# A change to a kernel

A Trainium2 kernel in Tile. Each change is traced through the code before it is run; then its result is given, and at the end why.

## The inputs

From the reference program:

~~~python
D_MODEL = 1024
BATCH = 1
SEQ = 1024
DEPTH = 1
CHUNK = 64
Q_BLOCK = 128
ATT_HEADS = 8
HEAD_DIM = 64
ATT_WIDTH = ATT_HEADS * HEAD_DIM
LRU_WIDTH = D_MODEL - ATT_WIDTH
LRU_BLOCKS = 8
LRU_BLOCK_DIM = LRU_WIDTH // LRU_BLOCKS
CONV_WIDTH = 4
LRU_C = 8.0
D_FF = -(-8 * D_MODEL // (3 * 256)) * 256
IN_WIDTH = 3 * ATT_WIDTH + ATT_HEADS + 2 * LRU_WIDTH
NORM_EPS = 1e-6
kernel_name = "hymba_fox_rglru_swiglu_layer"
_drawn_inputs = setup_inputs
def setup_inputs(seed: int = 0) -> dict:
    key = jax.random.key(seed)
    ks = jax.random.split(key, 20)
    f32 = jnp.float32
    nrm = lambda k, shape, s: jax.random.normal(k, shape, f32) * s
    x = jax.random.normal(ks[0], (BATCH, SEQ, D_MODEL), f32)
    norm1_g = 1.0 + nrm(ks[1], (DEPTH, D_MODEL), 0.02)
    w_in = nrm(ks[2], (DEPTH, D_MODEL, IN_WIDTH), D_MODEL ** -0.5)
    q_norm_g = 1.0 + nrm(ks[3], (DEPTH, HEAD_DIM), 0.02)
    k_norm_g = 1.0 + nrm(ks[4], (DEPTH, HEAD_DIM), 0.02)
    b_f = 2.0 + nrm(ks[5], (DEPTH, ATT_HEADS), 0.5)
    conv_w = nrm(ks[6], (DEPTH, CONV_WIDTH, LRU_WIDTH), CONV_WIDTH ** -0.5)
    conv_b = nrm(ks[7], (DEPTH, LRU_WIDTH), 0.01)
    w_a = nrm(ks[8], (DEPTH, LRU_BLOCKS, LRU_BLOCK_DIM, LRU_BLOCK_DIM), LRU_BLOCK_DIM ** -0.5)
    b_a = nrm(ks[9], (DEPTH, LRU_WIDTH), 0.01)
    w_x = nrm(ks[10], (DEPTH, LRU_BLOCKS, LRU_BLOCK_DIM, LRU_BLOCK_DIM), LRU_BLOCK_DIM ** -0.5)
    b_x = nrm(ks[11], (DEPTH, LRU_WIDTH), 0.01)
    ac = jax.random.uniform(ks[12], (DEPTH, LRU_WIDTH), f32, 0.9, 0.999)
    a0 = ac ** (1.0 / LRU_C)
    lam = jnp.log(a0) - jnp.log1p(-a0)
    attn_out_g = 1.0 + nrm(ks[13], (DEPTH, ATT_WIDTH), 0.02)
    lru_out_g = 1.0 + nrm(ks[14], (DEPTH, LRU_WIDTH), 0.02)
    w_out = nrm(ks[15], (DEPTH, D_MODEL, D_MODEL), D_MODEL ** -0.5)
    norm2_g = 1.0 + nrm(ks[16], (DEPTH, D_MODEL), 0.02)
    w_gate = nrm(ks[17], (DEPTH, D_MODEL, D_FF), D_MODEL ** -0.5)
    w_up = nrm(ks[18], (DEPTH, D_MODEL, D_FF), D_MODEL ** -0.5)
    w_down = nrm(ks[19], (DEPTH, D_FF, D_MODEL), D_FF ** -0.5)
    return {"x": x, "norm1_g": norm1_g, "w_in": w_in, "q_norm_g": q_norm_g,
            "k_norm_g": k_norm_g, "b_f": b_f, "conv_w": conv_w, "conv_b": conv_b,
            "w_a": w_a, "b_a": b_a, "w_x": w_x, "b_x": b_x, "lam": lam,
            "attn_out_g": attn_out_g, "lru_out_g": lru_out_g, "w_out": w_out,
            "norm2_g": norm2_g, "w_gate": w_gate, "w_up": w_up, "w_down": w_down}
def setup_inputs(seed=0):
    import zlib
    import numpy as np
    out = dict(_drawn_inputs(seed))
    spreads = {}
    factors = {'q_norm_g': 5.483,
     'k_norm_g': 6.994,
     'b_a': 21.635,
     'b_x': 8.0,
     'attn_out_g': 58.458,
     'lru_out_g': 66.734,
     'norm2_g': 14.359}
    for name, (base, spread) in spreads.items():
        noise = np.random.default_rng([zlib.crc32(name.encode()), seed]).standard_normal(out[name].shape)
        drawn = base * np.exp(spread * noise) if base else spread * noise
        out[name] = jnp.asarray(drawn.astype(out[name].dtype))
    for name, factor in factors.items():
        out[name] = (out[name] * factor).astype(out[name].dtype)
    return out
~~~

## The kernel

This version passes the check below. Parts that the changes do not touch are left out, as marked.

~~~python
import math
from contextlib import ExitStack
import concourse.bass as bass
import concourse.tile as tile
from concourse import mybir
from concourse.masks import make_identity
from concourse._compat import with_exitstack
F32 = mybir.dt.float32
F32R = mybir.dt.float32r
BF16 = mybir.dt.bfloat16
I32 = mybir.dt.int32
AF = mybir.ActivationFunctionType
# ... lines 13 to 16 left out
P = 128
S = 1024
D = 1024
H = 8
HD = 64
AW = 512
FF = 2816
NB = S // P
# ... lines 25 to 29 left out
def hymba_layer(ctx: ExitStack, tc: tile.TileContext, x, norm1_g, w_in, q_norm_g, k_norm_g, b_f,
# ... lines 31 to 36 left out
    cp = ctx.enter_context(tc.tile_pool(name="cp", bufs=1))
    sl = ctx.enter_context(tc.tile_pool(name="sl", bufs=1))
    dr = ctx.enter_context(tc.tile_pool(name="dr", bufs=1, space=DRAM))
    psp = ctx.enter_context(tc.tile_pool(name="psp", bufs=1, space=PSUM))
    def slot(tag, name, dt=F32, shape=(P, 1024)):
        return sl.tile(list(shape), dt, tag=tag, name=name)
    def big(tag, name, shape=(P, 4, 1024)):
        return sl.tile(list(shape), F32R, tag=tag, name=name)
    BANKS = {"st": 3, "o": 2, "mx": 2, "tr": 1}
    A4, B4 = ("st", "st", "st", "tr"), ("o", "o", "mx", "mx")
    def bank(tag, name):
        return psp.tile([P, 512], F32, tag=tag, name=name, bufs=BANKS[tag])
# ... lines 49 to 52 left out
    def split(src, h, l, gain=None):
        if gain is None:
            act.copy(out=h, in_=src)
            dve.tensor_sub(out=l, in0=src, in1=f32(h))
        else:
            act.activation(out=h, in_=src, func=AF.Copy, scale=gain)
            dve.scalar_tensor_tensor(out=l, in0=src, scalar=gain, in1=f32(h), op0=ALU.mult, op1=ALU.subtract)
# ... lines 60 to 71 left out
    def hs(half):
        return slice(half * 512, (half + 1) * 512)
    xt = [None] * NB
# ... lines 75 to 85 left out
    for half in range(2):
        pe.matmul(gps[half], ones1[0:1, :], grow[0:1, hs(half)], start=True, stop=True)
# ... lines 88 to 97 left out
    bft = cp.tile([P, H], F32, name="bft")
    nlc = cp.tile([P, 4], F32, name="nlc")
    rsR = cp.tile([P, NB], F32, name="rsR")
    rsA = cp.tile([P, NB], F32, name="rsA")
    ss1 = cp.tile([P, NB], F32, name="ss1")
    rs1 = cp.tile([P, NB], F32, name="rs1")
    ss2 = cp.tile([P, NB], F32, name="ss2")
    rs2 = cp.tile([P, NB], F32, name="rs2")
    fz = cp.tile([P, H, NB], F32, name="fz")
    Ag, Lg, CW, CB, BA, BX, LM, QG, KG = 0, 4, 8, 24, 28, 32, 36, 40, 41
    def col(i):
        return vcol[:, i:i + 1]
    fd = dr.tile([2, H, S], F32, name="fd")
    rd = dr.tile([H, S], F32, name="rd")
    x1d = dr.tile([S, D], F32, name="x1d")
    def small_constants():
# ... lines 114 to 118 left out
        for r0, n, src in ((Ag, 4, attn_out_g), (Lg, 4, lru_out_g), (CB, 4, conv_b), (BA, 4, b_a), (BX, 4, b_x), (LM, 4, lam)):
            sp.dma_start(out=vrow[r0:r0 + n, :], in_=src[0].rearrange("(t p) -> t p", p=P))
        sp.dma_start(out=vrow[CW:CW + 16, :], in_=conv_w[0].rearrange("j (t p) -> (j t) p", p=P))
        for r0, src in ((QG, q_norm_g), (KG, k_norm_g)):
            for o in range(2):
                sp.dma_start(out=vrow[r0:r0 + 1, o * HD:(o + 1) * HD], in_=src[0:1, :])
        sp.dma_start(out=bft, in_=b_f[0:1, :].broadcast_to([P, H]))
# ... lines 126 to 128 left out
        dve.tensor_scalar(out=vcol[:, QG:QG + 1], in0=vcol[:, QG:QG + 1], scalar1=1.0 / math.sqrt(HD), scalar2=None, op0=ALU.mult)
        lm = vcol[:, LM:LM + 4]
# ... lines 131 to 133 left out
        dve.scalar_tensor_tensor(out=e4, in0=lm, scalar=-1.0, in1=lm, op0=ALU.mult, op1=ALU.max)
        act.activation(out=e4, in_=e4, func=AF.Exp, scale=-1.0)
# ... lines 136 to 139 left out
        dve.tensor_scalar(out=d4, in0=lm, scalar1=-1.0, scalar2=0.0, op0=ALU.mult, op1=ALU.max)
# ... lines 141 to 151 left out
    def transposed_split(xn, b, dst):
        for kg in range(2):
            ps = any_bank(f"tp{b}_{kg}")
            for j in range(4):
                kc = kg * 4 + j
                pe.transpose(ps[:, j * P:(j + 1) * P], xn[:, kc * P:(kc + 1) * P], ident)
            h, l = dst(b, kg)
            split(ps.rearrange("p (k t) -> p k t", k=4), h, l)
# ... lines 160 to 162 left out
    hT = [(lambda kc: hA[:, kc], lambda kc: hB[kc // 4][:, kc % 4]),
          (lambda kc: hC[:, kc], lambda kc: hD[kc // 4][:, kc % 4])]
    def norm1_block(b):
        xn = slot("r%d" % (b % 2), f"xn{b}")
        act.activation(out=xn, in_=xt[b], func=AF.Square, accum_out=ss1[:, b:b + 1])
        rstd(rs1[:, b:b + 1], ss1[:, b:b + 1], D, neghalf[:, 0:1])
        if b == 0:
            for half in range(2):
                dve.scalar_tensor_tensor(out=xn[:, hs(half)], in0=xt[b][:, hs(half)], scalar=rs1[:, b:b + 1], in1=gps[half], op0=ALU.mult, op1=ALU.mult)
            for half in range(2):
                act.copy(out=gbc[:, hs(half)], in_=gps[half])
        else:
            dve.scalar_tensor_tensor(out=xn, in0=xt[b], scalar=rs1[:, b:b + 1], in1=gbc, op0=ALU.mult, op1=ALU.mult)
        ts = slice((b % 4) * P, (b % 4 + 1) * P)
        def dst(b, kg):
            if b < 4:
                return hA[:, kg * 4:kg * 4 + 4, ts], hB[kg][:, :, ts]
            return hC[:, kg * 4:kg * 4 + 4, ts], hD[kg][:, :, ts]
        transposed_split(xn, b, dst)
    VW = 65
    KA, QA, KB, QB = range(4)
    sets = [None, None]
    QM = [None, None]
    stage = {}
# ... lines 187 to 203 stand in the diff
        rows = slice(o * HD, (o + 1) * HD)
        for dst, src in ((QM[o][:HD, :], "qh"), (kbs[h % 3][:HD, :], "kh")):
            sp.dma_start(out=f32(dst), in_=f32(stage[src][rows, :]))
        sp.dma_start(out=f32(kbs[h % 3][65:67, :]), in_=fd[:, h, :])
    def load_rest(h):
        o, s = h % 2, sets[h % 2]
        rows = slice(o * HD, (o + 1) * HD)
        for dst, src in ((s[:HD, QA, :], "qh"), (s[:HD, KA, :], "kh"), (s[:HD, QB, :], "ql"), (s[HD:, KA, :], "kl"),
                         (s[HD:, QA, :], "qh")):
            sp.dma_start(out=f32(dst), in_=f32(stage[src][rows, :]))
    def max_steps(h):
        s, qm, kb = sets[h % 2], QM[h % 2], kbs[h % 3]
        nm = cp.tile([P, 16], F32, tag="nm", name=f"nm{h}", bufs=2)
        steps = []
        def mk_step(qb):
            def step():
                n = qb + 1
                for ch, (j0, j1) in enumerate([(0, min(n, 4))] + ([(4, n)] if n > 4 else [])):
                    nk = (j1 - j0) * P
                    ps = bank("mx", f"mx{h}_{qb}_{ch}")
                    w = max(nk, 256)
                    diag = j1 == n
                    pe.matmul(ps[:, :w], qm[:67, qb * P:(qb + 1) * P], kb[:67, j0 * P:j0 * P + w], start=True, stop=not diag)
                    if diag:
                        pe.matmul(ps[:, nk - P:nk], identb, mq, start=False, stop=True)
                    dve.tensor_reduce(out=nm[:, ch * 8 + qb:ch * 8 + qb + 1], in_=ps[:, :nk], axis=AX.X, op=ALU.max, negate=True)
            return step
        def rows(half):
            def step():
                if half:
                    dve.tensor_tensor(out=nm[:, 4:8], in0=nm[:, 4:8], in1=nm[:, 12:16], op=ALU.min)
                ps = bank("mx", f"mt{h}{half}")
                pe.transpose(ps[:4, :P], nm[:, 4 * half:4 * half + 4], ident)
                mr = cp.tile([4, P], F32R, tag="mr", name=f"mr{h}{half}", bufs=4)
# ... lines 238 to 248 stand in the diff
        rstd_newton(dst[:, b0:b1], ps[:, b0:b1], n, b1 - b0)
    with tc.tile_pool(name="pp", bufs=1) as pp:
        CH = {"g0": (2056, 256), "g1": (2312, 256), "x0": (1544, 256), "x1": (1800, 256), "k0": (512, 256), "k1": (768, 256),
              "q0": (0, 256), "q1": (256, 256), "v0": (1024, 256), "v1": (1280, 256)}
        ORDER = ["g0", "g1", "x0", "x1", "v0", "v1", "k0", "k1", "q0", "q1"]
        W = {}
        def load_w(c):
            c0, n = CH[c]
            q = []
            for kk in range(4):
                if c == "g1":
                    raw = slot("x%d" % kk, f"wr{c}_{kk}", F32, (P, 2, 264))
                elif c == "g0" and kk == 3:
                    raw = slot("s3", f"wr{c}_{kk}", F32, (P, 2, 264))
                else:
                    raw = pp.tile([P, 2, 264], F32, tag="wr", name=f"wr{c}_{kk}", bufs=3)
                rows = w_in[0, kk * 256:(kk + 1) * 256, :].rearrange("(k p) c -> p k c", p=P)
                sp.dma_start(out=raw[:, :, :n], in_=rows[:, :, c0:c0 + n])
                if c == "k0":
                    sp.dma_start(out=raw[:, :, 256:264], in_=rows[:, :, 1536:1544])
# ... lines 269 to 272 left out
                else:
                    h = pp.tile([P, 2, 264], F32R, tag="wh", name=f"wh{c}_{kk}", bufs=6)
                    l = pp.tile([P, 2, 264], F32R, tag="wl", name=f"wl{c}_{kk}", bufs=6)
                with tc.high_priority(offset=0 if c == "g0" else None):
                    split(raw[:, :, :w], h[:, :, :w], l[:, :, :w])
                q.append((h, l))
# ... lines 279 to 283 left out
        def proj_A(c, groups, evac, hooks=()):
            ps = [any_bank(f"pa{c}{t2}{t0}") for t2, t0, n in groups]
            for kc in range(KC):
                h, l = W[c][kc // 2]
                for g, (t2, t0, n) in enumerate(groups):
                    wh = h[:, kc % 2, t2 * P:(t2 + 1) * P]
                    wl = l[:, kc % 2, t2 * P:(t2 + 1) * P]
                    ts = slice(t0 % 512, t0 % 512 + n)
                    xh, xl = (f(kc)[:, ts] for f in hT[t0 // 512])
                    for m, (a, r) in enumerate(((wh, xh), (wh, xl), (wl, xh))):
                        pe.matmul(ps[g][:, :n], a, r, start=(kc == 0 and m == 0), stop=(kc == KC - 1 and m == 2))
                if kc % 2 and hooks:
                    hooks[kc // 2]()
            for g, (t2, t0, n) in enumerate(groups):
                evac(ps[g][:, :n], t2, slice(t0, t0 + n))
        def proj_B(c, blocks, n, evac, *tags, hooks=()):
            ps = [any_bank(f"pb{c}{b}", *tags) for b in blocks]
            for kc in range(KC):
                h, l = W[c][kc // 2]
                wh, wl = h[:, kc % 2, :n], l[:, kc % 2, :n]
                for g, b in enumerate(blocks):
                    ts = slice((b % 4) * P, (b % 4 + 1) * P)
                    xh, xl = hT[b // 4][0](kc)[:, ts], hT[b // 4][1](kc)[:, ts]
                    for m, (a, r) in enumerate(((xh, wh), (xl, wh), (xh, wl))):
                        pe.matmul(ps[g][:, :n], a, r, start=(kc == 0 and m == 0), stop=(kc == KC - 1 and m == 2))
                if kc % 2 and hooks:
                    hooks[kc // 2]()
# ... lines 311 to 318 left out
        for b in range(4, NB):
# ... lines 320 to 322 left out
            def f(ps, t2, ts):
                act.activation(out=G[2 * c + t2][:, ts], in_=ps, func=AF.Gelu_apprx_tanh)
            return f
        for pr in range(4):
            for c in (0, 1):
                proj_A("g%d" % c, [(0, pr * 256, 256), (1, pr * 256, 256)], evac_g(c))
                if pr < 3:
                    norm1_block(2 * pr + 2 + c)
            if pr == 1:
# ... lines 332 to 337 left out
        for g, src in ((0, w_a), (1, w_x)):
            for o in range(2):
                sp.dma_start(out=wgr[o * HD:(o + 1) * HD, g, :, o * HD:(o + 1) * HD],
                             in_=src[0].rearrange("(t two) d e -> two d t e", two=2)[o])
        split(wgr, wgh, wgl)
        sqR = cp.tile([P, S], F32, tag="sqacc", name="sqR")
# ... lines 344 to 347 left out
            def f(ps, t2, ts):
                act.copy(out=xr[2 * c + t2][:, ts], in_=ps)
            return f
        xcs = {}
        def lru_conv(t):
            xc = slot(("x0", "k0", "x0", "k2")[t], f"xc{t}")
            act.activation(out=xc, in_=xr[t], func=AF.Identity, scale=col(CW + 12 + t), bias=col(CB + t))
            for d in (1, 2, 3):
                dve.scalar_tensor_tensor(out=xc[:, d:], in0=xr[t][:, :S - d], scalar=col(CW + 4 * (3 - d) + t), in1=xc[:, d:], op0=ALU.mult, op1=ALU.add)
            xs = [slot(tag, f"xs{t}{half}", F32R, (P, 2, 512)) for half, tag in enumerate(("x1", "r%d" % t))]
            for half in range(2):
                split(xc[:, hs(half)], xs[half][:, 0], xs[half][:, 1])
            xcs[t] = xc, xs
        def lru_gates(t):
# ... lines 362 to 365 left out
            def piece(half, g, dst, bias):
                def f():
                    ps = bank(("tr", "mx")[g], f"lg{t}{half}{g}")
                    for m, (a, v) in enumerate(((wgh, 0), (wgh, 1), (wgl, 0))):
                        pe.matmul(ps, a[:, g, t, :], xss[half][:, v], start=(m == 0), stop=(m == 2))
                    act.activation(out=dst[:, hs(half)], in_=ps, func=AF.Sigmoid, bias=col(bias + t))
                return f
            return [piece(half, g, dst, bias) for half in range(2) for g, (dst, bias) in enumerate(((r, BA), (i, BX)))]
        def lru(t):
            xc, xss, r, i = xcs[t]
            e = pp.tile([P, S], F32, tag="sq", name=f"e{t}")
            w = slot("r%d" % t, f"w{t}")
            act.activation(out=e, in_=r, func=AF.Exp, scale=n2lc[:, t:t + 1], bias=lnhalf)
            act.activation(out=r, in_=r, func=AF.Tanh, scale=nlc[:, t:t + 1])
# ... lines 380 to 383 left out
            act.activation(out=r, in_=r, func=AF.Sqrt, scale=4.0)
# ... lines 385 to 389 left out
            if t == 0:
                act.activation(out=sqR, in_=r, func=AF.Square)
            else:
                act.activation(out=i, in_=r, func=AF.Square)
# ... lines 394 to 396 left out
            split(r, rech[t], recl[t], gain=col(Lg + t))
# ... lines 398 to 402 left out
            def f(ps, b):
                act.copy(out=vn[c][b // 4][:, b % 4, :], in_=ps[:, :256])
            return f
        def evac_qk(c, dst, nm):
            def f(ps, b):
                act.copy(out=dst[c][b // 4][:, b % 4, :], in_=ps[:, :256])
                if nm == "k" and c == 0:
                    act.copy(out=fz[:, :, b], in_=ps[:, 256:264])
                if b % 4 == 3:
                    o = dst[c][b // 4].rearrange("p b (h d) -> p (b h) d", d=HD)
                    if (nm, c, b) == ("q", 1, 7):
                        sq = cp.tile([P, 16, HD], F32, tag="sqacc", name="sqlast")
                    else:
                        sq = pp.tile([P, 16, HD], F32, tag="sq", name=f"sq{nm}{c}{b}")
                    act.activation(out=sq, in_=o, func=AF.Square)
                    rs = cp.tile([P, 16], F32, tag="rs", name=f"rs{nm}{c}{b}", bufs=2)
                    dve.reduce_sum(out=rs, in_=sq, axis=AX.X)
                    rstd_newton(rs, rs, HD, 16)
                    dve.tensor_mul(out=o, in0=o, in1=rs.unsqueeze(2).broadcast_to([P, 16, HD]))
            return f
        def alloc(dst, c, tag):
            for half in range(2):
                dst[c][half] = slot("%s%d" % (tag, 2 * c + half), f"{tag}n{c}{half}", F32, (P, 4, 256))
        def proj_vkq(c, dst, evac, n=256, mid=None, hooks=(), late=None):
            next_w(c)
            alloc(dst, int(c[1]), c[0])
            proj_B(c, range(4), n, evac, hooks=hooks)
            if c == "q1":
# ... lines 431 to 437 stand in the diff
                if mid:
                    mid()
                proj_B(c, range(4, NB), n, evac)
                if late:
                    late()
        def log_f():
            dve.tensor_add(out=fz, in0=fz, in1=bft.unsqueeze(2).broadcast_to([P, H, NB]))
            z = fz.rearrange("p h b -> p (h b)")
            ft_ = cp.tile([P, 64], F32, name="ft_")
            fe = cp.tile([P, 64], F32, name="fe")
            fp = cp.tile([P, 64], F32, name="fp")
            dve.scalar_tensor_tensor(out=ft_, in0=z, scalar=-1.0, in1=z, op0=ALU.mult, op1=ALU.max)
            act.activation(out=ft_, in_=ft_, func=AF.Tanh, scale=0.5)
            dve.tensor_scalar(out=fe, in0=ft_, scalar1=3.0, scalar2=None, op0=ALU.add)
# ... lines 452 to 458 left out
        def log_f2():
# ... lines 460 to 462 left out
            pool.memset(one8[:H], 1.0)
            for half in range(2):
                ps = bank("tr", f"fT{half}")
                for b in range(4):
                    pe.transpose(ps[:H, b * P:(b + 1) * P], fe.rearrange("p (h b) -> p b h", b=NB)[:, half * 4 + b, :], ident)
                dve.tensor_copy(out=nlf[:H, hs(half)], in_=ps[:H, :])
            nF = slot("x2", "nF")
            dve.tensor_tensor_scan(out=nF[:H], data0=one8[:H], data1=nlf[:H], initial=0.0, op0=ALU.mult, op1=ALU.add)
            Fh = slot("x3", "Fh", F32R)
            Fl = slot("x0", "Fl", F32R)
            split(nF[:H], Fh[:H], Fl[:H])
            sp.dma_start(out=fd[0], in_=f32(Fh[:H]))
            sp.dma_start(out=fd[1], in_=f32(Fl[:H]))
# ... lines 476 to 482 left out
        lru_conv(1)
        lru(0)
        proj_A("x1", [(1, 0, 512), (1, 512, 512)], evac_x(1))
        def lru_mid(t):
            def f():
                if t < 3:
                    lru_conv(t + 1)
                lru(t)
            return f
        for t, (c, dst, ev, n) in enumerate((("v0", vn, evac_v(0), 256), ("v1", vn, evac_v(1), 256), ("k0", kn, evac_qk(0, kn, "k"), 264))):
            proj_vkq(c, dst, ev, n, mid=lru_mid(t + 1), hooks=lru_gates(t + 1))
        fes = [None]
        def f1():
# ... lines 496 to 502 stand in the diff
            QM[0], QM[1] = qms[:, 0, :], qms[:, 1, :]
            for n in (KB, QB):
                pool.memset(f32(sets[0][64:67, n, :]), 1.0)
            pool.memset(f32(qms[64:67, 0:2, :]), 1.0)
            pool.memset(f32(qms[64:65, 0:2, :]), 0.0)
            kbs[0] = sets[0][:, KB, :]
            load_max(0)
            load_rest(0)
        proj_vkq("q1", qn, evac_qk(1, qn, "q"), mid=first_head)
    sets[1] = big("hC", "set1")
    for n in (KB, QB):
        pool.memset(f32(sets[1][64:67, n, :]), 1.0)
    kbs[1] = sets[1][:, KB, :]
    load_max(1)
# ... lines 517 to 519 left out
    atth = [None] * 4
    attl = [None] * 4
    az_stack = ExitStack()
    az = az_stack.enter_context(tc.tile_pool(name="az", bufs=1))
    kb2 = az.tile([P, S], F32R, name="kb2")
# ... lines 525 to 527 left out
    for i in range(2):
        vh = az.tile([P, NB + 1, VW], F32R, name=f"vh{i}")
        vl = az.tile([P, NB + 1, VW], F32R, name=f"vl{i}")
        for t_, c_ in ((vh, 1.0), (vl, 0.0)):
            pool.memset(f32(t_[:, :, HD:VW]), c_)
            pool.memset(f32(t_[:, NB, :HD]), 0.0)
        vsets.append((vh, vl))
    sqA = cp.tile([P, S], F32, tag="sqacc", name="sqA")
    def vprep(h):
        c, cc = h // 4, (h % 4) * HD
        vh, vl = vsets[h % 2]
        for half in range(2):
            src = vn[c][half][:, :, cc:cc + HD]
            h_, l_ = vh[:, half * 4:half * 4 + 4, :HD], vl[:, half * 4:half * 4 + 4, :HD]
            act.copy(out=h_, in_=src)
            pool.tensor_sub(out=l_, in0=src, in1=f32(h_))
    attr = [None] * 4
    dqs = [None] * 4
    nring = [0]
    def att_steps(h):
# ... lines 548 to 553 left out
        def mk_step(half, j):
            jmax = 4 * half + 3
            def scores():
                off = max(j - 4 * half, 0) * P
                m0 = off
                if off == 3 * P:
                    off = 2 * P
                qs = half * 512 + off
                N = 512 - off
                ps = bank("st", f"st{h}_{half}_{j}")
                diag = j >= 4 * half
                pe.matmul(ps[:, off:], s[:, KA, j * P:(j + 1) * P], s[:, QA, qs:qs + N], start=True, stop=False)
                pe.matmul(ps[:, off:], kb[:67, j * P:(j + 1) * P], s[:67, QB, qs:qs + N], start=False, stop=not diag)
                if diag:
                    pe.matmul(ps[:, off:m0 + P], identb, mk[:, 2 * P - (m0 + P - off):], start=False, stop=True)
                pt = az.tile([P, 512], F32, tag="pt", name=f"pt{h}_{half}_{j}", bufs=3)
                i = nring[0] % 4
# ... lines 571 to 577 stand in the diff
                dve.tensor_sub(out=pl[:, off:], in0=pt[:, off:], in1=f32(ph[:, off:]))
                state[half, j] = (off, ph, pl)
            def pv():
                off, ph, pl = state[half, j]
                if j == 0:
                    state[half] = bank("o", f"o{h}_{half}")
                ot = state[half]
                for m, (a, r) in enumerate(((vhf, ph), (vlf, ph), (vhf, pl))):
# ... lines 586 to 592 stand in the diff
                    if h == 7:
                        finish_half(half, oe)
                        return
                    sp.dma_start(out=attr[p][o * HD:(o + 1) * HD, hs(half)], in_=oe[:HD, :])
# ... lines 597 to 614 stand in the diff
        dve.reciprocal(out=dq, in_=dq)
        sp.dma_start(out=rd[2 * p + o0:2 * p + o1, :].rearrange("o (f p i) -> p (o f) i", f=2, i=4), in_=dq)
        rb = az.tile([P, S], F32, tag="rb", name=f"rb{p}")
# ... lines 618 to 626 stand in the diff
            attl[3] = slot("k3", "attl3", F32R)
        ps = bank("mx", f"den{half}")
        for j in range(4):
            pe.matmul(ps[:, j:j + 1], oe[HD:VW, j * P:(j + 1) * P], ones1[HD:VW, 0:1], start=True, stop=True)
        rc = dqs[3][:, 2 + half, :]
        dve.reciprocal(out=rc, in_=ps[:, :4])
        ps = bank("mx", f"rec{half}")
        for j in range(4):
# ... lines 635 to 644 stand in the diff
        for k2 in (0, 2):
            raw = az.tile([P, 2, 256], F32, tag="wor", name=f"wor{c4}{k2}", bufs=2)
            sp.dma_start(out=raw, in_=w_out[0, (4 + k2) * P:(6 + k2) * P, c4 * 256:(c4 + 1) * 256].rearrange("(k p) c -> p k c", p=P))
            split(raw, t[:, 0, k2:k2 + 2, :], t[:, 1, k2:k2 + 2, :])
        wr_tile[0] = t
    def fill_unit(c4, b):
        cs = slice(c4 * 256, (c4 + 1) * 256)
        xp = az.tile([P, 256], F32, tag="xp", name=f"xp{c4}{b}", bufs=2)
        sp.dma_start(out=xp, in_=x[0, b * P:(b + 1) * P, cs])
        ps = bank("tr", f"fl{c4}{b}")
        t, n = wr_tile[0], 0
        for kc in range(4):
            ah, al = rech[kc][:, b * P:(b + 1) * P], recl[kc][:, b * P:(b + 1) * P]
            for a, r in ((ah, t[:, 0, kc, :]), (al, t[:, 0, kc, :]), (ah, t[:, 1, kc, :])):
                pe.matmul(ps[:, :256], a, r, start=(n == 0), stop=(n == 11))
                n += 1
        dve.scalar_tensor_tensor(out=xp, in0=ps[:, :256], scalar=rsR[:, b:b + 1], in1=xp, op0=ALU.mult, op1=ALU.add)
        sp.dma_start(out=x1d[b * P:(b + 1) * P, cs], in_=xp)
    fills = []
    for c4 in range(4):
        fills.append(lambda c4=c4: fill_load(c4))
# ... lines 666 to 674 stand in the diff
            if kc == 0:
                wr_tile[1] = big("hA", "wah")
            woa.append((wr_tile[1][:, kc, :], slot("x%d" % kc, f"wal{kc}", F32R)))
        h, l = woa[kc]
# ... lines 679 to 700 stand in the diff
            sc()
            pend.append(pv)
            if len(pend) > LAG[h]:
                pend.pop(0)()
            while ne < len(extra) and (ne + 1) * RATE[h] <= (i + 1) * len(extra):
                extra[ne]()
                ne += 1
            while fills and nf * len(steps) < (i + 1) * FILL[h]:
                fills.pop(0)()
                nf += 1
        if h + 2 < H:
            load_rest(h + 2)
        if h == 6:
            while fills:
                fills.pop(0)()
# ... lines 716 to 721 left out
    def mm_out(groups):
        for kc in range(4):
            wh, wl = woa[kc]
            for ps, b, half in groups:
                bh, bl = atth[kc][:, b * P:(b + 1) * P], attl[kc][:, b * P:(b + 1) * P]
                for m, (a, r) in enumerate(((bh, wh), (bl, wh), (bh, wl))):
                    pe.matmul(ps, a, r[:, hs(half)], start=(kc == 0 and m == 0), stop=(kc == 3 and m == 2))
    az_stack.close()
    NPR = NFT // 2
    gz = ctx.enter_context(tc.tile_pool(name="gz", bufs=1))
# ... lines 732 to 747 left out
    def load_raw(nm, n):
        src = w_gate if nm == "g" else w_up
        for j in range(2):
            raw = slot("v%d" % (2 * (nm == "u") + j), f"{nm}raw{n}{j}", F32, (P, 4, 256))
            sp.dma_start(out=raw, in_=src[0, j * 512:(j + 1) * 512, n * 256:(n + 1) * 256].rearrange("(k p) c -> p k c", p=P))
# ... lines 753 to 755 left out
    def op_tiles(name):
        return (gz.tile([P, 4, P], F32R, tag="ah", name=name + "h", bufs=7),
                gz.tile([P, 4, P], F32R, tag="al", name=name + "l", bufs=7))
    def make_op(src, name):
        h, l = op_tiles(name)
        split(src, h, l)
        return h, l
    gd = dr.tile([NFT, P, S], F32, name="gd")
# ... lines 764 to 766 left out
    def spill(n, i):
        f, g = 2 * n + i, gts[n][i]
        sp.dma_start(out=gd[f], in_=g)
        if f < ND:
            s3 = tz.tile([P, 512], F32, tag="s3", name=f"s3_{f}", bufs=2)
            dve.tensor_sub(out=s3, in0=g[:, :512], in1=g[:, 512:])
            sp.dma_start(out=sd[f], in_=s3)
    def product(ps, ops, bb, first, last):
        ah, al = ops
        m = 0
        for k in range(4):
            for a, b in ((ah, bb[0]), (ah, bb[1]), (al, bb[0])):
                pe.matmul(ps, a[:, k, :], chunk(b, k), start=first and m == 0, stop=last and m == 11)
                m += 1
    def classic(nm, i, half, ops):
# ... lines 782 to 784 left out
        g = gts[0][i][:, hs(half)]
# ... lines 786 to 791 left out
        for nm in "gu":
            for j in range(2):
                ops0[nm, i, j] = make_op(blk(nm, i, j), f"c{nm}{i}{j}")
    with tc.tile_pool(name="nz", bufs=1) as nz:
        g2 = nz.tile([P, D], F32, name="g2")
        sp.dma_start(out=g2, in_=norm2_g[0:1, :].broadcast_to([P, D]))
        for b in range(4, NB):
            sp.dma_start(out=x1[b], in_=x1d[b * P:(b + 1) * P, :])
        x2d = dr.tile([S, D], F32, name="x2d")
        def norm2_block(b):
            xn = nz.tile([P, D], F32, tag="xn", name=f"x2n{b}", bufs=1)
            act.activation(out=xn, in_=x1[b], func=AF.Square, accum_out=ss2[:, b:b + 1])
# ... lines 804 to 806 left out
            for kg in range(4):
                ps = any_bank(f"t2{b}{kg}", A4)
                for j in range(2):
                    kc = kg * 2 + j
                    pe.transpose(ps[:, j * P:(j + 1) * P], xn[:, kc * P:(kc + 1) * P], ident)
                h, l = (t[kg % 2][:, :, ts] for t in B[kg // 2, b // 4])
                split(ps[:, :256].rearrange("p (k t) -> p k t", k=2), h, l)
        for b0, nb in ((0, 2), (2, 1), (3, 1), (4, 1), (5, 1), (6, 1), (7, 1)):
            groups = [(any_bank(f"wa{b}{half}", B4), b, half) for b in range(b0, b0 + nb) for half in range(2)]
            mm_out(groups)
            if b0 in (0, 3):
                sumsq_to_rstd(sqA, rsA, AW, bank("tr", f"ssA{b0}"), *((0, 4) if b0 == 0 else (4, 8)))
            for ps, b, half in groups:
                dve.scalar_tensor_tensor(out=x1[b][:, hs(half)], in0=ps, scalar=rsA[:, b:b + 1], in1=x1[b][:, hs(half)], op0=ALU.mult, op1=ALU.add)
# ... lines 821 to 830 left out
        seq = ("o1 g00 N7 tc0 t30 rw t31 g10 t32 g11 tc1 g01 u00 tc2 t33 mk0 u01 mk1 "
               "mk2 sp0 tc3 t41 t43 t42 mk3 u10 mk4 s33 t40 u11 s32 sp1 s30 s31 mk5 mk6").split()
# ... lines 833 to 836 left out
    tz = ctx.enter_context(tc.tile_pool(name="tz", bufs=1))
    def temp(name):
        return tz.tile([P, 512], F32, tag="sf", name=name, bufs=4)
    ND = NFT // 2
    TD = {"T1": 0, "T3": 1, "T4": 2, "T2": 3}
# ... lines 842 to 844 left out
    def load_wd(f):
        wds[f] = wd = tz.tile([P, 4, 512], F32, tag="wd", name=f"wd{f}", bufs=1)
        for i in range(2):
            rows = slice((ND * i + f) * P, (ND * i + f + 1) * P)
            sp.dma_start(out=wd[:, 2 * i:2 * i + 2, :], in_=w_down[0, rows, :].rearrange("p (j c) -> p j c", j=2))
# ... lines 850 to 869 left out
    def t_chain(k):
# ... lines 871 to 873 left out
        split(t1, *ck(T1, k))
        if k % 2 == 0:
            sums["4"] = cp.tile([P, S], F32, tag="sqacc", name=f"t4_{k}")
        t4 = sums["4"][:, hs(k % 2)]
        minus_sum(pool, ck(B21, k), t2, t4)
        split(t2, *ck(T2, k))
        sums[4, k] = t4
    def t_4(k):
        split(sums[4, k], *ck(T4, k))
    def t_3(k):
        if k % 2 == 0:
            sums["3"] = slot(("x2", "x3")[k // 2], f"t3_{k}")
        t3 = sums["3"][:, hs(k % 2)]
        minus(pool, ck(B22, k), ck(B12, k), t3)
        sums[3, k] = t3
    def split_3(k):
        split(sums[3, k], *ck(T3, k))
    class Step:
        def __init__(self, nm, n):
            self.nm, self.n, self.ops, self.S = nm, n, {}, None
        def sums(self):
# ... lines 895 to 897 left out
            s1, s2, s3, s4_ = (s4(temp(f"S{i}{nm}{n}")) for i in range(1, 5))
# ... lines 899 to 902 left out
            self.S = s1, s2, s3, s4_
        def make(self, i):
# ... lines 905 to 907 left out
            src = (lambda: blk(nm, 0, 0), lambda: blk(nm, 0, 1), lambda: self.S[1], lambda: self.S[0],
                   lambda: self.S[3], lambda: self.S[2], lambda: blk(nm, 1, 1))[i]()
            self.ops[i] = make_op(src, f"a{nm}{self.n}{i}")
        def run(self, after):
# ... lines 912 to 918 left out
            G = {(i, j): gts[n][i][:, hs(j)] for i in range(2) for j in range(2)}
# ... lines 920 to 951 left out
    for q in seq[i7 + 1:]:
# ... lines 953 to 956 left out
        elif q == "rw":
            load_raw("g", 1)
            load_raw("u", 1)
            steps = [Step(nm, n) for n in range(1, NPR) for nm in "gu"]
        elif q[:2] == "mk":
            steps[0].make(int(q[2]))
# ... lines 963 to 966 left out
    held = {}
# ... lines 968 to 977 left out
    def load_d(nm, k0, pl):
        held[nm, k0] = pl
        i, j = int(nm[1]) - 1, int(nm[-1]) - 1
        while pl:
# ... lines 982 to 985 left out
            if nm in TD:
                src = td[k0:k0 + m, :, TD[nm], :].rearrange("f p c -> p f c")
            elif nm == "S3":
                src = sd[k0:k0 + m].rearrange("f p t -> p f t")
            elif nm[0] == "A":
                f0 = ND * j + k0
                src = gd[f0:f0 + m, :, hs(i)].rearrange("f p t -> p f t")
            else:
                f0 = ND * i + k0
                src = w_down[0, f0 * P:(f0 + m) * P, hs(j)].rearrange("(f p) c -> p f c", p=P)
            sp.dma_start(out=u[:, m0:m0 + m, :], in_=src)
# ... lines 997 to 1006 left out
        if nm not in SUMS:
            return raw[nm, k]
        if (nm, k) not in sum_d:
# ... lines 1010 to 1018 left out
    def operand(n, i):
        if n < len(dsteps):
            h, l = (t.rearrange("p k c -> p (k c)") for t in op_tiles(f"d{n}{i}"))
            split(src_d[n][i], h, l)
            ops_d[n, i] = h, l
    x2t = {}
    def load_x2(i, j, pl):
        x2t[i, j] = pl
        for b in range(4):
            sp.dma_start(out=at(pl, b), in_=x2d[(4 * i + b) * P:(4 * i + b + 1) * P, hs(j)])
    def write(i, j, b, src):
        sp.dma_start(out=out[0, (4 * i + b) * P:(4 * i + b + 1) * P, hs(j)], in_=src)
# ... lines 1031 to 1056 left out
    for k, st in enumerate(steps):
        def after(i):
# ... lines 1059 to 1063 left out
            if k + 1 < len(steps):
                steps[k + 1].make(i)
# ... lines 1066 to 1098 left out
    for n, (nm, a_, b_, pos) in enumerate(dsteps):
# ... lines 1100 to 1106 left out
        for to, k0, of, m0 in NEXT.get((nm, pos), ()):
# ... lines 1108 to 1145 left out
        (ah, al), (bh, bl) = ops_d.pop((n, 0)), ops_d.pop((n, 1))
# ... lines 1147 to 1163 left out
def kernel(**inputs):
# ... lines 1165 to 1171 left out
    for name in _INS:
        a = _np.ascontiguousarray(inputs[name])
        arrays[f"in_{name}_dram"] = a
        args.append(nc.dram_tensor(f"in_{name}_dram", a.shape, _mybir.dt.from_np(a.dtype), kind="ExternalInput").ap())
    for i, (shape, dtype) in enumerate(_OUTS):
        dt = _mybir.dt.from_np(_np.dtype(dtype))
        args.append(nc.dram_tensor(f"out_{i}_dram", shape, dt, kind="ExternalOutput").ap())
# ... lines 1179 to 1182 left out
~~~

## The check

Each version is built for the chip and then run in the instruction-level simulator with its race detector on. The run must end, and the outputs must be finite and agree with the reference within bounds. A version can fail by a data race, a semaphore race, a deadlock, NaN or inf, wrong values, a read of memory that it has not written, or a refusal by the build. The simulator fills memory that was never written with NaN and refuses most reads of bytes that still belong to an earlier tile. Tile gives a tile its slot at its first write; tiles of one tag take their slots in the order in which the code first writes them, while other ready work may be reordered; a deadlock over slots is found when the kernel is built.

## Change 1, to the kernel above

~~~diff
--- before.py
+++ after.py
@@ -187,17 +187,21 @@
     qn = [[None] * 2 for _ in range(2)]
     kn = [[None] * 2 for _ in range(2)]
     vn = [[None] * 2 for _ in range(2)]
-    def prep(p):
+    def prep_steps(p):
         c, cc = p // 2, (p % 2) * P
+        steps = []
         for nm, src, g, th, tl in (("k", kn, KG, "x0", "x1"), ("q", qn, QG, "x2", "x3")):
-            h = slot(th, f"{nm}h{p}", F32R)
-            l = slot(tl, f"{nm}l{p}", F32R)
-            for half in range(2):
+            def piece(half, nm=nm, src=src, g=g, th=th, tl=tl):
+                if half == 0:
+                    stage[nm + "h"] = slot(th, f"{nm}h{p}", F32R)
+                    stage[nm + "l"] = slot(tl, f"{nm}l{p}", F32R)
+                h, l = stage[nm + "h"], stage[nm + "l"]
                 ps = bank("st" if p == 0 and half else "tr", f"tr{p}{nm}{half}")
                 for b in range(4):
                     pe.transpose(ps[:, b * P:(b + 1) * P], src[c][half][:, b, cc:cc + P], ident)
                 split(ps, h[:, hs(half)], l[:, hs(half)], gain=col(g))
-            stage[nm + "h"], stage[nm + "l"] = h, l
+            steps += [lambda half=half, f=piece: f(half) for half in range(2)]
+        return steps
     kbs = [None] * 3
     def load_max(h):
         p, o = h // 2, h % 2
@@ -238,11 +242,8 @@
                 act.copy(out=mr, in_=ps[:4, :P])
                 sp.dma_start(out=f32(s[64:65, QB, hs(half)]), in_=f32(mr))
             return step
-        for half in range(2):
-            for qb in range(4 * half, 4 * half + 4):
-                steps.append(mk_step(qb))
-            steps.append(rows(half))
-        return steps
+        m = [mk_step(qb) for qb in range(NB)]
+        return m[:5] + [rows(0)] + m[5:], rows(1)
     def sumsq_to_rstd(sq, dst, n, ps, b0=0, b1=NB):
         for b in range(b0, b1):
             pe.matmul(ps[:, b:b + 1], sq[:, b * P:(b + 1) * P], ones1[:, 0:1], start=True, stop=True)
@@ -431,7 +432,8 @@
                 mid()
                 sumsq_to_rstd(sqR, rsR, AW, bank("tr", "ssR"))
                 proj_B(c, (4, 5), n, evac, ("st", "st", "o", "o"))
-                for s in max_steps(0):
+                first, last_row = max_steps(0)
+                for s in first + [last_row]:
                     s()
                 proj_B(c, (6, 7), n, evac, ("st", "st", "o", "o"))
             else:
@@ -496,7 +498,8 @@
             fes[0] = log_f()
         proj_vkq("k1", kn, evac_qk(1, kn, "k"), mid=f1)
         proj_vkq("q0", qn, evac_qk(0, qn, "q"), mid=log_f2)
-        prep(0)
+        for f in prep_steps(0):
+            f()
         def first_head():
             sets[0] = big("hA", "set0")
             qms = big("hB", "qms", (P, 2, 1024))
@@ -571,7 +574,7 @@
                 nring[0] += 1
                 ph, pl = ringh[:, i, :], ringl[:, i, :]
                 act.activation(out=pt[:, off:], in_=ps[:, off:], func=AF.Exp)
-                if nring[0] % 2:
+                if nring[0] % 4:
                     act.copy(out=ph[:, off:], in_=pt[:, off:])
                 else:
                     dve.tensor_copy(out=ph[:, off:], in_=pt[:, off:])
@@ -586,7 +589,7 @@
                     pe.matmul(ot[:, off:], a[:, j * VW:j * VW + P], r[:, off:], start=(j == 0 and m == 0), stop=(j == jmax and m == 2))
                 if j == jmax:
                     if o == 0 and half == 0:
-                        attr[p] = az.tile([P, S], F32, tag="attr", name=f"attr{p}")
+                        attr[p] = az.tile([P, S], F32, tag="attr", name=f"attr{p}", bufs=2)
                         dqs[p] = cp.tile([P, 4, 4], F32, tag="dq", name=f"dq{p}", bufs=2)
                     oe = az.tile([VW, 512], F32, tag="oe", name=f"oe{h}{half}", bufs=2)
                     act.copy(out=oe, in_=ot[:VW, :])
@@ -597,18 +600,24 @@
                     sp.dma_start(out=dqs[p][:, 2 * o + half, :], in_=oe[HD:VW, :])
             return scores, pv
         return [mk_step(half, j) for half in range(2) for j in range(4 * half + 4)]
-    def finish_pair(p):
-        rb = spread(p, (0, 1))
+    def finish_steps(p):
         a = attr[p]
-        atth[p] = slot("q%d" % p, f"atth{p}", F32R)
-        attl[p] = slot("k%d" % p, f"attl{p}", F32R)
-        pool.tensor_mul(out=a, in0=a, in1=rb)
-        split(a, atth[p], attl[p], gain=col(Ag + p))
-        if p == 0:
-            act.activation(out=sqA, in_=a, func=AF.Square)
-        else:
-            act.activation(out=rb, in_=a, func=AF.Square)
-            pool.tensor_add(out=sqA, in0=sqA, in1=rb)
+        u = {}
+        def start():
+            u["rb"] = spread(p, (0, 1))
+            atth[p] = slot("q%d" % p, f"atth{p}", F32R)
+            attl[p] = slot("k%d" % p, f"attl{p}", F32R)
+        def scale(half):
+            dve.tensor_mul(out=a[:, hs(half)], in0=a[:, hs(half)], in1=u["rb"][:, hs(half)])
+        def parts(half):
+            split(a[:, hs(half)], atth[p][:, hs(half)], attl[p][:, hs(half)], gain=col(Ag + p))
+        def square(half):
+            if p == 0:
+                act.activation(out=sqA[:, hs(half)], in_=a[:, hs(half)], func=AF.Square)
+            else:
+                act.activation(out=u["rb"][:, hs(half)], in_=a[:, hs(half)], func=AF.Square)
+                dve.tensor_add(out=sqA[:, hs(half)], in0=sqA[:, hs(half)], in1=u["rb"][:, hs(half)])
+        return [start] + [lambda f=f, half=half: f(half) for f in (scale, parts, square) for half in range(2)]
     def spread(p, heads):
         o0, o1 = heads[0], heads[-1] + 1
         dq = dqs[p][:, 2 * o0:2 * o1, :]
@@ -618,9 +627,11 @@
         for o in heads:
             sp.dma_start(out=rb[o * HD:(o + 1) * HD, :], in_=rd[2 * p + o:2 * p + o + 1, :].broadcast_to([HD, S]))
         return rb
-    def finish_6():
-        rb = spread(3, (0,))
-        pool.tensor_mul(out=attr[3][:HD, :], in0=attr[3][:HD, :], in1=rb[:HD, :])
+    rb6 = []
+    def finish_6a():
+        rb6.append(spread(3, (0,)))
+    def finish_6b():
+        dve.tensor_mul(out=attr[3][:HD, :], in0=attr[3][:HD, :], in1=rb6[0][:HD, :])
     def finish_half(half, oe):
         if atth[3] is None:
             atth[3] = slot("q3", "atth3", F32R)
@@ -635,10 +646,10 @@
             pe.matmul(ps[:HD, j * P:(j + 1) * P], rc[:, j:j + 1].broadcast_to([P, HD]), ident, start=True, stop=True)
         a = attr[3]
         dve.tensor_mul(out=a[HD:, hs(half)], in0=oe[:HD, :], in1=ps[:HD, :])
-        rb = az.tile([P, S], F32, tag="rb", name=f"rbl{half}")
+        rb = az.tile([P, 512], F32, tag="rbl", name=f"rbl{half}", bufs=1)
         split(a[:, hs(half)], atth[3][:, hs(half)], attl[3][:, hs(half)], gain=col(Ag + 3))
-        act.activation(out=rb[:, 512:], in_=a[:, hs(half)], func=AF.Square)
-        dve.tensor_add(out=sqA[:, hs(half)], in0=sqA[:, hs(half)], in1=rb[:, 512:])
+        act.activation(out=rb, in_=a[:, hs(half)], func=AF.Square)
+        dve.tensor_add(out=sqA[:, hs(half)], in0=sqA[:, hs(half)], in1=rb)
     wr_tile = [None, None]
     def fill_load(c4):
         t = big("hF", f"worec{c4}", (P, 2, 4, 256))
@@ -666,9 +677,7 @@
         fills += [lambda c4=c4, b=b: fill_unit(c4, b) for b in range(NB)]
     FILL = (4, 8, 4, 6, 6, 1, 3, 9)
     LAG = (3, 3, 2, 3, 2, 3, 3, 2)
-    RATE = (9, 12, 10, 10, 8, 9, 9, 12)
-    VP = (1, 3, 10, 6, 5, 6, 6, 1)
-    FIN = (3, 11, 10, 11, 8, 7, 3, 2)
+    RATE = (9, 12, 12, 10, 12, 9, 11, 12)
     woa = []
     def load_wa(kc, half):
         if half == 0:
@@ -679,22 +688,32 @@
         raw = az.tile([P, 512], F32, tag="wor", name=f"woa{kc}{half}", bufs=2)
         sp.dma_start(out=raw, in_=w_out[0, kc * P:(kc + 1) * P, hs(half)])
         split(raw, h[:, hs(half)], l[:, hs(half)])
+    rest_row = []
+    def others(h):
+        row = [rest_row.pop()] if rest_row else []
+        if h == 7:
+            wa = [lambda kc=kc, half=half: load_wa(kc, half) for kc in range(4) for half in range(2)]
+            return row + [finish_6a] + wa[:1] + [finish_6b] + wa[1:]
+        m, last_row = max_steps(h + 1)
+        rest_row.append(last_row)
+        v = [lambda: vprep(h + 1)]
+        lm = [lambda: load_max(h + 2)] if h < 6 else []
+        pr = prep_steps(h // 2 + 1) if h % 2 == 0 and h < 6 else []
+        if h == 0:
+            return pr[:2] + v + pr[2:] + lm + m
+        if h % 2:
+            return row + lm + m[:3] + v + m[3:]
+        f = finish_steps(h // 2 - 1)
+        e = row + pr + lm + m[:1]
+        if h == 6:
+            e += m[1:3]
+            m = m[2:]
+        e += f[:1] + m[1:3] + v + m[3:4] + f[1:2] + m[4:5] + f[2:3] + m[5:6] + f[3:4]
+        return e + [x for y in zip(f[4:], m[6:]) for x in y] + f[4 + len(m[6:]):] + m[6 + len(f[4:]):]
     vprep(0)
     pend = []
     for h in range(H):
-        extra = []
-        if h % 2 == 0 and h + 2 < H:
-            extra.append(lambda: prep(h // 2 + 1))
-        if h + 2 < H:
-            extra.append(lambda: load_max(h + 2))
-        if h + 1 < H:
-            extra += max_steps(h + 1)
-            extra.insert(VP[h], lambda: vprep(h + 1))
-        if h >= 2 and h % 2 == 0:
-            extra.insert(FIN[h], lambda: finish_pair(h // 2 - 1))
-        if h == 7:
-            extra += [lambda kc=kc, half=half: load_wa(kc, half) for kc in range(4) for half in range(2)]
-            extra.insert(3, finish_6)
+        extra = others(h)
         steps = att_steps(h)
         ne = nf = 0
         for i, (sc, pv) in enumerate(steps):
~~~

### Trace

1. Hunks in diff order.
- `prep` becomes `prep_steps`, four closures. They touch slots x0 to x3, banks `tr`/`st` and `stage`.
- `max_steps` returns `m[:5] + [rows(0)] + m[5:]` (nine steps) and `rows(1)` separately. They touch `nm`, `mx` and row 64 of `s[.., QB, ..]`.
- The q1 path runs all ten steps. `prep(0)` becomes a loop over the four pieces.
- `nring[0] % 4` moves some copies from dve to act.
- `attr` gets `bufs=2`.
- `finish_pair` becomes `finish_steps`, seven closures. `tensor_mul` and the `sqA` add move from pool to dve, in halves.
- `finish_6` splits into `finish_6a`/`finish_6b`. `finish_half` uses a new tag `rbl`, [P,512].
- `RATE` changes, `VP` and `FIN` go, and `others(h)` builds the list.

2. Closures. `piece` binds `nm, src, g, th, tl` as defaults, and `lambda half=half, f=piece` binds both. With `half == 0` the slots enter `stage`; `half == 1` finds them there. The k pieces are not confused with the q pieces. The `finish_steps` lambdas bind `f` and `half`, giving start, scale0, scale1, parts0, parts1, square0, square1.

3. Are any steps lost or doubled in `others`? `m` has 9 and `f` has 7.
- h=2: row, pr×4, lm, m0, f0, m1, m2, v, m3, f1, m4, f2, m5, f3, f4, m6, f5, m7, f6, m8: 23 items, all present.
- h=6: row, m0, m1, m2, then `m = m[2:]`. `m[1:3]` is original 3 and 4, `m[3:4]` original 5, and `m[4:5]`, `m[5:6]` original 6 and 7. The zip pairs f4 with original 8, and `f[5:]` adds f5 and f6. That is 18 items.
- Odd h below 7: 12 items. h=0: 15. h=7: 1+1+1+1+7 = 11.

The largest RATE is 12 over 12 score steps, so `(ne + 1) * RATE <= 12 * len` holds for every item and each list drains inside its head.

4. Is the deferred `rows(1)` emitted before half-1 scores read QB row 64, columns 512 and up? Half 1 starts at i=4. The row is item 0. At h=1, 12 <= 12(i+1) gives i=0; at h=7, 12 <= 11(i+1) gives i=1; the others give i=0. Half 0 reads only columns below 512 (off 256 plus N 256 ends at 512), and `rows(0)` wrote those in the previous head. `rest_row.pop()` precedes the append, so head h receives its own row. Closed by those counts.

5. `nm`. `rows(0)` runs after qb 0 to 4 and transposes columns 0:4, all written. `rows(1)` reads 4:8 and 12:16: qb 4 to 7 write `qb` and `8+qb`. By then all nine steps have run. `nm` has two buffers; nm(h+1) is first written after `rows(1)` of h and takes the slot of nm(h-1), whose last use was in head h-1. `mr` has four buffers.

6. Does `vprep(h+1)` overwrite V that a pending `pv` of head h-1 still needs? `pend` enters each head after head 0 with 3 entries, because head 0's LAG is 3, the `if` pops at most one per step and LAG never exceeds 3. Those entries leave at i=0, 1, 2. `vprep` positions:
- h=1: item 5, 72 <= 12(i+1), i=5.
- h=3: 60 <= 12(i+1), i=4.
- h=5: 54 <= 12(i+1), i=4.
- h=2 and 4: item 10, 132 <= 23(i+1), i=5.
- h=6: item 7, 88 <= 18(i+1), i=4.
- h=0 has no earlier head on set 1.

All come after i=2, so each old reader is traced before the new writer.

7. Is `spread(p, (0,1))` emitted before the odd head's last `dqs` DMA? That DMA sits in the third pop, i=2. f0 at h=2 and 4 is item 7: 96 <= 23(i+1), i=4. At h=6 it is item 4: 55 <= 18(i+1), i=3. For h=7, `finish_6a` is item 1: 24 <= 11(i+1), so i=2. Same trip, but the loop executes `pend.pop(0)()` above `extra[ne]()`, so the DMAs for `dqs[3][:, 1, :]` and `attr[3][:HD, 512:]` are already traced. This is the tightest margin, and it holds.

8. `finish_6b` is item 3: 48 <= 11(i+1), i=4. `finish_half(0)` belongs to head 7's j=3, which pops at i=6, and reads all 128 partitions of `a[:, hs(0)]`. The scaled lower half exists by then.

9. `attr`. `a = attr[p]` is evaluated when `others(h)` is called; attr[0] was set in head 0, attr[1] in head 2, attr[2] in head 4. attr[1] is first written near i=6 of head 2 while finish(0) still reads attr[0]: two slots cover that. attr[2] takes attr[0]'s slot in head 4, after head 2 drained, and attr[3] takes attr[1]'s in head 6, whose finish drained in head 4. No slot cycle.

10. `rb` keeps one buffer: users are pairs 0, 1, 2 and then `rb6` in head 7, each after the previous list drained. `square(half)` overwrites `u["rb"]` only after `scale(half)` read it. `rbl` frees `finish_half` from that slot; its two tiles are written and read in order. `sqA` halves are both written with p == 0 before any add.

11. Slots and stage. atth[0], [1], [2] take q0, q1, q2 in heads 2, 4, 6. `qn` c=0 was last transposed by prep 1 in head 0, c=1 by prep 3 in head 4. k tags follow the same pattern. `load_max(h+2)` follows `pr` at even heads and finds the same pair at odd heads. It rewrites QM[h%2] after max steps of h ended, and `rows(1)` does not read QM. hA becomes `wah` only in head 7, which uses sets[1]. `load_rest(1)` is not in the printed lines; `load_rest(7)` follows head 5, before x0 is reused.

12. Operands. dve multiplies SBUF with SBUF at equal start partitions (0); the copies on act or dve have identical shapes. The Trainium skill's page "PSUM — Partial Sum Buffer" bars GpSimd from PSUM; nothing new gives pool such an operand.

13. Space. az grows by 4096 bytes for `attr` and 2048 for `rbl`, 6144 per partition. The total needs tiles whose declarations are left out, so it cannot be formed; nothing printed shows an overflow.

14. Weighing. The riskiest new access is `finish_6a` reading `dqs[3]` in the same trip as the last `pv` of head 6, closed by the pop standing before the extras. The deferred row and `vprep` have margin. What remains uncertain is the unseen space total. The forecast is a pass.

Verdict before the run: it passes the check (chance of passing: 86 in 100).

### Result

The version passed the check. It also gave the right result on a Trainium2 chip.

## Why change 1 passed

A near version deadlocked:

~~~text
DeadlockException: Deadlock detected!
Tile rbl0_5311 (needed by I-5314, InstActivation from kernel.py::651) is waiting for a slot of tag 'rb' of pool 'az' (bufs=1); all of that tag's slots are held by rb3_5268.
Tile graw00_5781 (needed by I-5782, InstDMACopy from kernel.py::771) is waiting for a slot of tag 'v0' of pool 'sl' (bufs=1); all of that tag's slots are held by x1_0_5183.
Tile graw01_5783 (needed by I-5784, InstDMACopy from kernel.py::771) is waiting for a slot of tag 'v1' of pool 'sl' (bufs=1); all of that tag's slots are held by x1_1_5184.
[cut]
~~~

From that version to this one:

~~~diff
--- before.py
+++ after.py
@@ -647,8 +647,8 @@
         a = attr[3]
         dve.tensor_mul(out=a[HD:, hs(half)], in0=oe[:HD, :], in1=ps[:HD, :])
-        rb = az.tile([P, S], F32, tag="rb", name=f"rbl{half}")
+        rb = az.tile([P, 512], F32, tag="rbl", name=f"rbl{half}", bufs=1)
         split(a[:, hs(half)], atth[3][:, hs(half)], attl[3][:, hs(half)], gain=col(Ag + 3))
-        act.activation(out=rb[:, 512:], in_=a[:, hs(half)], func=AF.Square)
-        dve.tensor_add(out=sqA[:, hs(half)], in0=sqA[:, hs(half)], in1=rb[:, 512:])
+        act.activation(out=rb, in_=a[:, hs(half)], func=AF.Square)
+        dve.tensor_add(out=sqA[:, hs(half)], in0=sqA[:, hs(half)], in1=rb)
     wr_tile = [None, None]
     def fill_load(c4):
@@ -694,5 +694,5 @@
         if h == 7:
             wa = [lambda kc=kc, half=half: load_wa(kc, half) for kc in range(4) for half in range(2)]
-            return row + wa[:2] + [finish_6a] + wa[2:4] + [finish_6b] + wa[4:]
+            return row + [finish_6a] + wa[:1] + [finish_6b] + wa[1:]
         m, last_row = max_steps(h + 1)
         rest_row.append(last_row)
~~~

The deciding place is head 7, where `finish_6b` and `finish_half(0)` both touch `attr[3]`, and `finish_6b` is the last reader of the `rb` tile. Three entries are pending on entry, so `finish_half(0)` pops at i=6. The line `return row + [finish_6a] + wa[:1] + [finish_6b] + wa[1:]` makes `finish_6b` item 3 of 11: 48 <= 55 gives i=4, before it. The tag `rbl` also removes the need for that slot.

In the near version `finish_6a` is item 3 (i=4) and `finish_6b` item 6: 84 <= 88 gives i=7. `rb3_5268` fills the single `rb` slot. `rbl0_5311`, needed by I-5314, comes at i=6, while the slot's last reader is written one trip later. That reader, the `tensor_mul` of `finish_6b`, also overwrites the part of `attr[3]` that I-5314 reads, so it cannot be moved ahead of I-5314. The message names this pair of tiles. Its `v0`/`v1` lines are likely knock-on waits.

The rule comes from the check's statement that tiles of one tag are first written in code order, from the message's "bufs=1", and from that overwrite in the code.

By the code, the order edit alone would end this cycle. The tag edit alone would end it too, but `split` would then read the lower half of `attr[3]` before its scaling, so wrong values are likely. Neither single edit was run.

The trace in hindsight. Step 8 decided it: `finish_6b` at i=4 against `finish_half(0)` at i=6. Step 10 closed the slot side with "`rbl` frees `finish_half` from that slot". Step 14 ranked `finish_6a` riskiest, while the near version broke one place further on, at `finish_6b`; the trace had closed that place but gave it little weight. Two points rested on left-out lines: the space total in step 13, and where `load_rest(1)` is issued in step 11. The successful build settles that the added 6144 bytes fit. The simulator and the chip run gave right results with `load_rest(1)` where the left-out lines place it.

To carry over. When deferred closures are reordered beside a lagged pop queue, compute the trip of each closure and each pop. Then check that the last reader of a one-buffer tile, and any scaling of shared data, is written before the next user of that tag or data.
